# A change to a kernel

A Trainium2 kernel in Tile for eight cores. Each change is traced through the code before it is run; then its result is given, and at the end why.

## The inputs

From the reference program:

~~~python
D_MODEL = 1024
BATCH = 1
SEQ = 2048
DEPTH = 1
CHUNK = 64
GMLP_BLOCK = 128
SB_QBLOCK = 128
MIX_WIDTH = D_MODEL
WIDTH_A = MIX_WIDTH // 2
WIDTH_B = MIX_WIDTH - WIDTH_A
HEAD_DIM = 64
HEADS_A = WIDTH_A // HEAD_DIM
HEADS_B = WIDTH_B // HEAD_DIM
IN_WIDTH = 3 * WIDTH_A + 4 * WIDTH_B
DEEPNORM_ALPHA = (2 * DEPTH) ** 0.25
DEEPNORM_BETA = (8 * DEPTH) ** -0.25
LN_EPS = 1e-5
kernel_name = "hybrid_gmlp_stickbreaking_deepnorm_adaln"
_first_inputs = setup_float32
_narrow_inputs = setup_float32
_drawn_inputs = setup_float32
def setup_float32(seed: int = 0) -> dict:
    key = jax.random.key(0)
    ks = jax.random.split(key, 12)
    f32 = jnp.float32
    x = jax.random.normal(ks[0], (BATCH, SEQ, D_MODEL), f32)
    c = jax.random.normal(ks[1], (BATCH, D_MODEL), f32)
    w_ada = jax.random.normal(ks[2], (DEPTH, D_MODEL, 3 * D_MODEL), f32) * (0.1 * D_MODEL ** -0.5)
    b_ada = jax.random.normal(ks[3], (DEPTH, 3 * D_MODEL), f32) * 0.02
    w_in = jax.random.normal(ks[4], (DEPTH, D_MODEL, IN_WIDTH), f32) * D_MODEL ** -0.5
    ln_v_g = 1.0 + 0.02 * jax.random.normal(ks[5], (DEPTH, WIDTH_A), f32)
    ln_v_b = 0.02 * jax.random.normal(ks[6], (DEPTH, WIDTH_A), f32)
    w_spatial = jax.random.normal(ks[7], (DEPTH, HEADS_A, GMLP_BLOCK, GMLP_BLOCK), f32) * GMLP_BLOCK ** -0.5
    b_spatial = 1.0 + 0.02 * jax.random.normal(ks[8], (DEPTH, HEADS_A, GMLP_BLOCK), f32)
    w_out = jax.random.normal(ks[9], (DEPTH, MIX_WIDTH, D_MODEL), f32) * (MIX_WIDTH ** -0.5 * DEEPNORM_BETA)
    ln_g = 1.0 + 0.02 * jax.random.normal(ks[10], (DEPTH, D_MODEL), f32)
    ln_b = 0.02 * jax.random.normal(ks[11], (DEPTH, D_MODEL), f32)
    return {"x": x, "c": c, "w_ada": w_ada, "b_ada": b_ada, "w_in": w_in,
            "ln_v_g": ln_v_g, "ln_v_b": ln_v_b, "w_spatial": w_spatial, "b_spatial": b_spatial,
            "w_out": w_out, "ln_g": ln_g, "ln_b": ln_b}
def setup_float32(seed=0):
    import zlib
    import numpy as np
    out = dict(_first_inputs(seed))
    spreads = {}
    factors = {'b_ada': 4.771,
     'ln_v_g': 8.0,
     'ln_v_b': 8.0,
     'b_spatial': 8.0,
     'ln_g': 2.923,
     'ln_b': 2.83}
    for name, (base, spread) in spreads.items():
        noise = np.random.default_rng([zlib.crc32(name.encode()), seed]).standard_normal(out[name].shape)
        drawn = base * np.exp(spread * noise) if base else spread * noise
        out[name] = __import__('jax').numpy.asarray(drawn.astype(out[name].dtype))
    for name, factor in factors.items():
        out[name] = (out[name] * factor).astype(out[name].dtype)
    return out
def setup_float32(seed=0):
    out = dict(_narrow_inputs(seed))
    wider = {'ln_v_g': 6.09, 'ln_v_b': 5.61, 'b_spatial': 5.46, 'ln_g': 3.28, 'ln_b': 3.29}
    for name, times in wider.items():
        mean = out[name].mean()
        out[name] = (mean + times * (out[name] - mean)).astype(out[name].dtype)
    return out
def setup_float32(seed=0):
    import zlib
    import numpy as np
    out = dict(_drawn_inputs(seed))
    spreads = {}
    factors = {}
    for name, (base, spread) in spreads.items():
        noise = np.random.default_rng([zlib.crc32(name.encode()), seed]).standard_normal(out[name].shape)
        drawn = base * np.exp(spread * noise) if base else spread * noise
        out[name] = __import__('jax').numpy.asarray(drawn.astype(out[name].dtype))
    for name, factor in factors.items():
        out[name] = (out[name] * factor).astype(out[name].dtype)
    return out
def setup_inputs():
    return {k: jnp.asarray(v).astype(jnp.bfloat16) for k, v in setup_float32(0).items()}
~~~

## The kernel

This version passes the check below.

~~~python
import concourse.bass as bass
import concourse.tile as tile
from concourse import mybir
BF = mybir.dt.bfloat16
F32 = mybir.dt.float32
I32 = mybir.dt.int32
AF = mybir.ActivationFunctionType
OP = mybir.AluOpType
AX = mybir.AxisListType
ET = mybir.EngineType
GROUPS = [list(range(8))]
ALPHA = 2.0 ** 0.25
ALPHA_HI = 1.1875
EPS = 1e-5
def input_shard_spec():
    ax = ("core_a", "core_b", "hbm")
    return {
        "w_ada": (None, None, ax),
        "b_ada": (None, ax),
        "ln_v_g": (None, ax),
        "ln_v_b": (None, ax),
        "w_spatial": (None, ax, None, None),
        "b_spatial": (None, ax, None),
    }
def rsqrt(nc, pool, var, n, tag):
    ve = pool.tile([128, n], F32, name=f"ve_{tag}")
    nc.vector.tensor_scalar(ve[:], var, 0.0, EPS, OP.max, OP.add)
    sh = pool.tile([128, n], I32, name=f"sh_{tag}")
    nc.vector.tensor_scalar(sh[:], ve[:].bitcast(I32), 1, None, OP.arith_shift_right)
    y = pool.tile([128, n], F32, name=f"y_{tag}")
    nc.vector.tensor_scalar(y[:].bitcast(I32), sh[:], -1.0, float(0x5F3759DF), OP.mult, OP.add)
    t = pool.tile([128, n], F32, name=f"t_{tag}")
    for _ in range(2):
        nc.vector.tensor_tensor(t[:], y[:], y[:], OP.mult)
        nc.vector.tensor_tensor(t[:], t[:], ve[:], OP.mult)
        nc.vector.tensor_scalar(t[:], t[:], -0.5, 1.5, OP.mult, OP.add)
        nc.vector.tensor_tensor(y[:], y[:], t[:], OP.mult)
    return y
def kernel(tc: tile.TileContext, ins: dict, outs: list) -> None:
    nc = tc.nc
    with (
        tc.sbuf_pool(name="const", bufs=1) as cp,
        tc.sbuf_pool(name="work", bufs=3) as wp,
        tc.psum_pool(name="ps", bufs=1) as pp,
        tc.manual_schedule(engines={ET.PE, ET.Activation, ET.DVE}),
    ):
        body(tc, nc, ins, outs, cp, wp, pp)
def body(tc, nc, ins, outs, cp, wp, pp):
    out = outs[0]
    mm = nc.tensor.matmul
    dve = nc.vector
    act = nc.scalar
    pid = nc.partition_id()
    x = ins["x"][0]
    w_in = ins["w_in"][0]
    w_out = ins["w_out"][0]
    early = tc.sbuf_pool(name="early", bufs=1)
    ep = early.__enter__()
    crow = cp.tile([8, 128], BF, name="crow")
    bada = cp.tile([3, 128], BF, name="bada")
    wada = ep.tile([128, 8, 384], BF, name="wada")
    nc.sync.dma_start(out=crow[:], in_=ins["c"][0].rearrange("(k p) -> k p", p=128))
    nc.sync.dma_start(out=bada[:], in_=ins["b_ada"][0].rearrange("(j p) -> j p", p=128))
    nc.sync.dma_start(out=wada[:], in_=ins["w_ada"][0].rearrange("(k p) n -> p k n", p=128))
    wt = ep.tile([128, 8, 448], BF, name="wt")
    w_in_v = w_in.rearrange("(k p) n -> p k n", p=128)
    def load_w(i, sec):
        return nc.sync.dma_start(out=wt[:, :, i * 64 : (i + 1) * 64], in_=w_in_v[:, :, bass.ds(pid * 64 + sec * 512, 64)])
    xs = ep.tile([128, 16, 1024], BF, name="xs")
    def load_x(t):
        return nc.sync.dma_start(out=xs[:, t : t + 2, :], in_=x[t * 128 : (t + 2) * 128, :].rearrange("(t p) d -> p t d", p=128))
    load_x(0)
    load_w(0, 3)
    load_w(1, 4)
    load_x(2)
    ident = cp.tile([128, 128], BF, name="ident")
    nc.gpsimd.memset(ident[:], 0.0)
    nc.gpsimd.affine_select(out=ident[:], in_=ident[:], pattern=[[-1, 128]], compare_op=OP.not_equal,
                            fill=1.0, base=0, channel_multiplier=1)
    ones = cp.tile([128, 128], BF, name="ones")
    dve.memset(ones[:], 1.0)
    kT = cp.tile([128, 2048], BF, name="kT")
    qT = cp.tile([128, 2048], BF, name="qT")
    dve.memset(kT[64:128, :], 0.0)
    dve.memset(qT[64:128, :], 0.0)
    vpad = cp.tile([128, 16, 128], BF, name="vpad")
    dve.memset(vpad[:, :, 0:64], 0.0)
    ptc = pp.tile([128, 8], BF, name="ptc", tag="misc", bufs=1)
    nc.tensor.transpose(ptc[:], crow[:], ident[:8, :8])
    cT = cp.tile([128, 8], BF, name="cT")
    dve.tensor_copy(cT[:], ptc[:])
    pm = pp.tile([128, 3], F32, name="pm", tag="misc", bufs=1)
    for j in range(3):
        mm(pm[:, j : j + 1], bada[:], ident[:3, j : j + 1], start=True, stop=False)
        for k in range(8):
            mm(pm[:, j : j + 1], wada[:, k, j * 128 : (j + 1) * 128], cT[:, k : k + 1], start=False, stop=(k == 7))
    modr = cp.tile([128, 3], F32, name="modr")
    gate_inst = dve.tensor_copy(modr[:], pm[:])
    modall = cp.tile([128, 8, 3], F32, name="modall")
    with tc.collective(replica_groups=GROUPS, shared_outs=[modall[:]], sems=1) as cc:
        inc = cc.remote_dma_broadcast_einops(modall[:], modr[:], remote_sem=cc.sems[0], repeat="R p f -> S p R f")
        cc.wait_inc(cc.sems[0], inc, acquire=[modall[:]])
    modf = modall[:].rearrange("p r f -> p (r f)")
    late_loads = [load_x(4), load_x(6), load_x(8), load_x(10), load_x(12), load_x(14)]
    late_loads += [load_w(4, 0), load_w(5, 1), load_w(6, 5), load_w(2, 2), load_w(3, 6)]
    for ld in late_loads:
        tc.add_manual_dep(ld.ins, gate_inst.ins.name, mybir.DependencyInfo(mybir.DependencyClass.Sync, mybir.DependencyReason.DATA), reason="queue order")
    lnvg = cp.tile([128, 64], BF, name="lnvg")
    lnvb = cp.tile([128, 64], BF, name="lnvb")
    wsp = cp.tile([128, 128], BF, name="wsp")
    bsp = cp.tile([128, 1], BF, name="bsp")
    nc.sync.dma_start(out=lnvg[:], in_=ins["ln_v_g"][0].partition_broadcast(128))
    nc.sync.dma_start(out=lnvb[:], in_=ins["ln_v_b"][0].partition_broadcast(128))
    nc.sync.dma_start(out=wsp[:], in_=ins["w_spatial"][0, 0])
    nc.sync.dma_start(out=bsp[:], in_=ins["b_spatial"][0, 0].rearrange("(p o) -> p o", o=1))
    wo = cp.tile([128, 8, 1024], BF, name="wo")
    nc.sync.dma_start(out=wo[0:64], in_=w_out[0:512, :].rearrange("(h p) n -> p h n", p=64))
    nc.sync.dma_start(out=wo[64:128], in_=w_out[512:1024, :].rearrange("(h p) n -> p h n", p=64))
    xr = cp.tile([128, 2, 1024], BF, name="xr")
    for c in range(4):
        nc.sync.dma_start(out=xr[(c % 2) * 64 : (c % 2) * 64 + 64, c // 2, :], in_=x[bass.ds(pid * 64 + c * 512, 64), :])
    lng = cp.tile([128, 512], BF, name="lng")
    lnb = cp.tile([128, 512], BF, name="lnb")
    for nh in range(2):
        for dst, nm in ((lng, "ln_g"), (lnb, "ln_b")):
            nc.sync.dma_start(out=dst[nh * 64 : nh * 64 + 64, :], in_=ins[nm][0, nh * 512 : (nh + 1) * 512].partition_broadcast(64))
    cs = cp.tile([128, 16, 128], BF, name="cs")
    nc.gpsimd.memset(cs[:, :, 0:64], 0.0)
    nc.gpsimd.memset(cs[:, :, 64:128], 1.0)
    for b in (64, 96):
        v = cs[:, :, b : b + 32]
        nc.gpsimd.affine_select(out=v, in_=v, pattern=[[1, 16], [-1, 32]], compare_op=OP.is_gt, fill=0.0, base=0, channel_multiplier=0)
    for b in (64, 96):
        v = kT[b : b + 16, :].rearrange("p (t f) -> p t f", f=128)
        nc.gpsimd.affine_select(out=v, in_=v, pattern=[[-1, 16], [0, 128]], compare_op=OP.not_equal,
                                fill=-1.0, base=0, channel_multiplier=1)
    tri = cp.tile([128, 128], BF, name="tri")
    nc.gpsimd.memset(tri[:], -1.0)
    nc.gpsimd.affine_select(out=tri[:], in_=tri[:], pattern=[[-1, 128]], compare_op=OP.is_ge,
                            fill=0.0, base=0, channel_multiplier=1)
    vcap = cp.tile([128, 128], BF, name="vcap")
    nc.gpsimd.memset(vcap[:], 3.0e38)
    nc.gpsimd.affine_select(out=vcap[:], in_=vcap[:], pattern=[[1, 128]], compare_op=OP.is_gt,
                            fill=0.0, base=0, channel_multiplier=-1)
    onesc = cp.tile([128, 128], BF, name="onesc")
    nc.gpsimd.memset(onesc[:], 1.0 / 128.0)
    ida = []
    for i, val in enumerate((ALPHA_HI, ALPHA - ALPHA_HI)):
        a = cp.tile([128, 128], BF, name=f"ida{i}")
        nc.gpsimd.tensor_scalar(a[:], ident[:], val, None, OP.mult)
        ida.append(a)
    pair = cp.tile([128, 128], F32, name="pair")
    nc.gpsimd.memset(pair[:], 0.0)
    for base in (0, 64, -64):
        nc.gpsimd.affine_select(out=pair[:], in_=pair[:], pattern=[[-1, 128]], compare_op=OP.not_equal,
                                fill=0.5, base=base, channel_multiplier=1)
    xT = cp.tile([128, 8, 2048], BF, name="xT")
    def tr(t):
        px = pp.tile([128, 8, 128], BF, name="px", tag="px", bufs=2)
        for k in range(8):
            nc.tensor.transpose(px[:, k, :], xs[:, t, k * 128 : (k + 1) * 128], ident[:])
        dst = xT[:, :, t * 128 : (t + 1) * 128]
        if t % 2 == 0:
            dve.tensor_copy(dst, px[:])
        else:
            act.copy(dst, px[:])
    for t in range(6):
        tr(t)
    shT = cp.tile([128, 8], BF, name="shT")
    sc1 = cp.tile([128, 8], F32, name="sc1")
    dve.tensor_scalar(sc1[:], modf[:, 8:16], 1.0, None, OP.add)
    dve.tensor_copy(shT[:], modf[:, 0:8])
    ws = cp.tile([128, 8, 448], BF, name="ws")
    def scale_w(lo, hi, eng):
        for k in range(8):
            eng.tensor_scalar(ws[:, k, lo:hi], wt[:, k, lo:hi], sc1[:, k : k + 1], None, OP.mult)
    scale_w(0, 128, dve)
    colb = cp.tile([128, 2], F32, name="colb")
    def col_bias(g, f):
        pb = pp.tile([128, 1], F32, name="pb", tag="misc", bufs=1)
        for k in range(8):
            mm(pb[:], wt[:, k, g * 128 : (g + 1) * 128], shT[:, k : k + 1], start=(k == 0), stop=(k == 7))
        dve.tensor_copy(colb[:, g : g + 1], pb[:])
    zs = cp.tile([128, 2048], BF, name="zs")
    ug = cp.tile([128, 16, 128], BF, name="ug")
    fill = []
    def add(cost, f):
        fill.append((cost, f))
    def unit_col(c, g):
        cols = slice(c * 512, (c + 1) * 512)
        p = [None]
        def step(k):
            def f():
                if k == 0:
                    p[0] = pp.tile([128, 512], F32, name="pcol", tag="pp", bufs=2)
                mm(p[0][:], ws[:, k, g * 128 : (g + 1) * 128], xT[:, k, cols], start=(k == 0), stop=(k == 7))
                if k == 7:
                    if g == 0:
                        dve.tensor_scalar(qT[0:64, cols], p[0][0:64, :], colb[0:64, 0:1], 0.125, OP.add, OP.mult)
                        dve.tensor_scalar(kT[0:64, cols], p[0][64:128, :], colb[64:128, 0:1], None, OP.add)
                    else:
                        dve.tensor_scalar(zs[:, cols], p[0][:], colb[:, 1:2], 0.5, OP.add, OP.mult)
            return f
        for k in range(8):
            add(512, step(k))
    rowb = cp.tile([128, 192], BF, name="rowb")
    def unit_row(t):
        p = [None]
        def step(j, k):
            def f():
                if j == 0 and k == 0:
                    p[0] = pp.tile([128, 2, 192], F32, name="prow", tag="pp", bufs=2)
                mm(p[0][:, j, :], xT[:, k, (t + j) * 128 : (t + j + 1) * 128], ws[:, k, 256:448], start=(k == 0), stop=False)
                if k == 7:
                    mm(p[0][:, j, :], onesc[:], rowb[:], start=False, stop=True)
                    if j == 1:
                        dve.tensor_copy(ug[:, t : t + 2, :], p[0][:, :, 0:128])
                        dve.tensor_copy(vpad[:, t : t + 2, 64:128], p[0][:, :, 128:192])
            return f
        for j in range(2):
            for k in range(8):
                add(192, step(j, k))
    def bias_rows():
        scale_w(256, 448, dve)
        shB = ep.tile([128, 8, 128], BF, name="shB")
        dve.tensor_copy(shB[:], shT[:].unsqueeze(2).to_broadcast([128, 8, 128]))
        pbr = pp.tile([128, 192], F32, name="pbr", tag="misc", bufs=1)
        for k in range(8):
            mm(pbr[:], shB[:, k, :], wt[:, k, 256:448], start=(k == 0), stop=(k == 7))
        dve.tensor_copy(rowb[:], pbr[:])
    def bias_z():
        scale_w(128, 256, dve)
        col_bias(1, None)
    lp = [None]
    L = {}
    def late_loads2():
        early.__exit__(None, None, None)
        late = tc.sbuf_pool(name="late", bufs=1, reuse_waits="tile")
        lp[0] = late.__enter__()
        L["pool"] = late
        dg = lp[0].tile([128, 8, 128], BF, name="dg")
        for j in range(8):
            nc.gpsimd.tensor_scalar(dg[:, j, :], ident[:], modf[:, 16 + j : 17 + j], None, OP.mult)
        gb = lp[0].tile([128, 1024], BF, name="gb")
        for n in range(2):
            pg = pp.tile([128, 512], F32, name="pg", tag="misc", bufs=1)
            mm(pg[:], ones[:], dg[:, n * 4 : n * 4 + 4, :], start=True, stop=True)
            dve.tensor_scalar(gb[:, n * 512 : (n + 1) * 512], pg[:], 1.0, None, OP.add)
        L["gb"] = gb
        L.update(wog=wo, xr=xr, lng=lng, lnb=lnb)
    def scale_wo(i):
        h, s = i // 2, slice((i % 2) * 512, (i % 2) * 512 + 512)
        dve.tensor_tensor(wo[:, h, s], wo[:, h, s], L["gb"][:, s], OP.mult)
    mixT = cp.tile([128, 2048], BF, name="mixT")
    def gmlp_a():
        l = lp[0]
        act.activation(ug[:, :, 64:128], ug[:, :, 64:128], AF.Gelu_apprx_tanh)
        act.activation(ug[:, :, 0:64], ug[:, :, 0:64], AF.Gelu_apprx_tanh)
        va = ug[:, :, 64:128]
        st = l.tile([128, 2, 16], F32, name="st")
        sqf = l.tile([128, 16, 64], F32, name="sqf")
        dve.tensor_reduce(st[:, 0, :], va, AX.X, OP.add)
        dve.tensor_tensor(sqf[:], va, va, OP.mult)
        dve.tensor_reduce(st[:, 1, :], sqf[:], AX.X, OP.add)
        stall = l.tile([128, 8, 32], F32, name="stall")
        with tc.collective(replica_groups=GROUPS, shared_outs=[stall[:]], sems=1) as cc:
            inc = cc.remote_dma_broadcast_einops(stall[:], st[:].rearrange("p a b -> p (a b)"), remote_sem=cc.sems[0],
                                                 repeat="R p f -> S p R f")
            cc.wait_inc(cc.sems[0], inc, acquire=[stall[:]])
        L["stall"] = stall
    def gmlp_b():
        l = lp[0]
        stall = L["stall"]
        va = ug[:, :, 64:128]
        tot = l.tile([128, 32], F32, name="tot")
        dve.tensor_reduce(tot[:], stall[:].rearrange("p r f -> p f r"), AX.X, OP.add)
        dve.tensor_scalar(tot[:], tot[:], 1.0 / 512.0, None, OP.mult)
        mu = tot[:, 0:16]
        var = l.tile([128, 16], F32, name="var")
        dve.tensor_tensor(var[:], mu, mu, OP.mult)
        dve.tensor_tensor(var[:], tot[:, 16:32], var[:], OP.subtract)
        rstd = rsqrt(nc, l, var[:], 16, "v")
        vh = l.tile([128, 16, 64], F32, name="vh")
        vhb = l.tile([128, 16, 64], BF, name="vhb")
        B3 = [128, 16, 64]
        dve.tensor_tensor(vh[:], va, mu.unsqueeze(2).to_broadcast(B3), OP.subtract)
        dve.tensor_tensor(vh[:], vh[:], rstd[:].unsqueeze(2).to_broadcast(B3), OP.mult)
        dve.tensor_tensor(vh[:], vh[:], lnvg[:].unsqueeze(1).to_broadcast(B3), OP.mult)
        dve.tensor_tensor(vhb[:], vh[:], lnvb[:].unsqueeze(1).to_broadcast(B3), OP.add)
        L["vhb"] = vhb
        nc.gpsimd.memset(wsp[0:64, 64:128], 0.0)
        bspf = l.tile([128, 1], F32, name="bspf")
        nc.gpsimd.tensor_copy(bspf[:], bsp[:])
        L["bspf"] = bspf
        L["wspT"] = l.tile([128, 128], BF, name="wspT")
        L["pgate"] = l.tile([128, 16, 64], BF, name="pgate")
    def gmlp_w():
        pw = pp.tile([128, 128], BF, name="pw", tag="misc", bufs=1)
        nc.tensor.transpose(pw[:], wsp[:], ident[:])
        dve.tensor_copy(L["wspT"][:], pw[:])
    def gmlp_mix(h):
        pg_ = L["pgate"]
        pmx = pp.tile([128, 8, 64], F32, name="pmx", tag="px", bufs=2)
        mm(pmx[:], L["wspT"][:], L["vhb"][:, h * 8 : (h + 1) * 8, :], start=True, stop=True)
        dve.scalar_tensor_tensor(pg_[:, h * 8 : (h + 1) * 8, :], pmx[:], L["bspf"][:], ug[:, h * 8 : (h + 1) * 8, 0:64],
                                 OP.add, OP.mult)
    def gmlp_t(h):
        pg_ = L["pgate"]
        pt = pp.tile([64, 8, 128], BF, name="pt", tag="px", bufs=2)
        for j in range(8):
            nc.tensor.transpose(pt[:, j, :], pg_[:, h * 8 + j, :], ident[:])
        cols = slice(h * 1024, (h + 1) * 1024)
        dve.tensor_tensor(mixT[0:64, cols], pt[:].rearrange("p a b -> p (a b)"), zs[0:64, cols], OP.mult)
    def silu(c):
        cols = slice(c * 512, (c + 1) * 512)
        th = wp.tile([128, 512], F32, name="th", bufs=2)
        act.activation(th[:], zs[:, cols], AF.Tanh)
        dve.scalar_tensor_tensor(zs[:, cols], th[:], 1.0, zs[:, cols], OP.add, OP.mult)
    col_bias(0, None)
    unit_col(0, 0)
    for _, f in fill:
        f()
    fill.clear()
    for c in range(1, 4):
        for t in range(4 * c, 4 * c + 4):
            if t >= 6:
                add(1024, lambda t=t: tr(t))
        unit_col(c, 0)
    add(1536, bias_rows)
    for t in range(0, 16, 2):
        unit_row(t)
    add(0, bias_z)
    add(0, late_loads2)
    add(0, gmlp_a)
    for c in range(4):
        unit_col(c, 1)
    total = sum(c for c, _ in fill)
    sps = {}
    pcs = {}
    def colsum(c, t, first, last):
        off = max(0, t - 4 * c) * 128
        if first:
            pcs[c] = pp.tile([128, 512], F32, name="pc", tag=("pc", "misc")[0], bufs=1)
        mm(pcs[c][:, off:], cs[:, t, :], sps[c, t][:], start=first, stop=last)
        if last:
            pc = pcs[c]
            cols = slice(c * 512, (c + 1) * 512)
            dve.tensor_copy(qT[64:96, cols], pc[64:96, :])
            hi = wp.tile([128, 512], BF, name="hi", bufs=2)
            dve.tensor_copy(hi[96:128, :], pc[96:128, :])
            dve.tensor_tensor(qT[96:128, cols], pc[96:128, :], hi[96:128, :], OP.subtract)
    def order(c):
        return [*range(4 * c, 4 * c + 4), *range(0, 4 * c)]
    blocks = [(c, t) for c in range(4) for t in order(c)]
    done = 0.0
    pend = []
    nwo = 0
    for i, (c, t) in enumerate(blocks):
        off = max(0, t - 4 * c) * 128
        pz = pp.tile([128, 512], F32, name="pzA", tag="pz", bufs=2)
        mm(pz[:, off:], kT[:, t * 128 : (t + 1) * 128], qT[:, c * 512 + off : (c + 1) * 512], start=True, stop=True)
        sp = cp.tile([128, 512 - off], BF, name=f"sp_{c}_{t}")
        sps[c, t] = sp
        act.activation(sp[:], pz[:, off:], AF.Softplus)
        if t >= 4 * c:
            nc.gpsimd.affine_select(out=sp[:, 0:128], in_=sp[:, 0:128], pattern=[[1, 128]], compare_op=OP.is_gt,
                                    fill=0.0, base=0, channel_multiplier=-1)
        pend.append((c, t, t == 4 * c, t == order(c)[-1]))
        goal = total * (i + 1) / len(blocks)
        while fill and done < goal:
            cost, f = fill.pop(0)
            f()
            done += cost
        if "gb" in L and nwo < 16:
            scale_wo(nwo)
            nwo += 1
        if len(pend) > 2:
            colsum(*pend.pop(0))
    for _, f in fill:
        f()
    for p in pend:
        colsum(*p)
    while nwo < 16:
        scale_wo(nwo)
        nwo += 1
    gmlp_b()
    gmlp_w()
    pzn = [0]
    pos = {}
    posn = [0]
    def av(c, t, w, off, first, last):
        if first:
            posn[0] += 1
            pos[c] = pp.tile([128, 512], F32, name="po", tag=("pc", "misc")[posn[0] % 2], bufs=1)
        mm(pos[c][:, off:], vpad[:, t, :], w[:, off:], start=first, stop=last)
        if last:
            cols = slice(c * 512, (c + 1) * 512)
            dve.tensor_tensor(mixT[64:128, cols], pos[c][64:128, :], zs[64:128, cols], OP.mult)
            a2a(c)
    recvs = {}
    def a2a(c):
        recv = lp[0].tile([128, 8, 64], BF, name=f"recv{c}")
        recvs[c] = recv
        src = mixT[:, c * 512 : (c + 1) * 512].rearrange("p (s f) -> p s f", f=64)
        with tc.collective(replica_groups=GROUPS, shared_outs=[recv[:]], sems=1) as cc:
            inc = cc.remote_dma_broadcast_einops(recv[:], src, remote_sem=cc.sems[0], rearrange="R p S f -> S p R f")
            cc.wait_inc(cc.sems[0], inc, acquire=[recv[:]])
    pys = {}
    def residual(c):
        py = pp.tile([128, 512], F32, name="py", tag="px", bufs=2)
        pys[c] = py
        for nh in range(2):
            for i in range(2):
                mm(py[nh * 64 : nh * 64 + 64, :], ida[i][:, (c % 2) * 64 : (c % 2) * 64 + 64], L["xr"][:, c // 2, nh * 512 : (nh + 1) * 512],
                   start=(i == 0), stop=False)
    def outproj(c):
        py = pys[c]
        l = lp[0]
        for h in range(8):
            for nh in range(2):
                mm(py[nh * 64 : nh * 64 + 64, :], recvs[c][:, h, :], L["wog"][:, h, nh * 512 : (nh + 1) * 512], start=False, stop=(h == 7))
        bst = l.tile([128, 6], F32, name=f"bst{c}")
        mv = l.tile([128, 2], F32, name=f"mv{c}")
        dve.bn_stats(bst[:], py[:])
        dve.bn_aggr(mv[:], bst[:])
        dve.scalar_tensor_tensor(mv[:, 1:2], mv[:, 0:1], mv[:, 0:1], mv[:, 1:2], OP.mult, OP.add)
        L["mv", c] = mv
    def norm(c):
        l = lp[0]
        py = pys[c]
        ps = pp.tile([128, 2], F32, name="pst", tag="px", bufs=2)
        mm(ps[:], pair[:], L["mv", c][:], start=True, stop=True)
        me = l.tile([128, 2], F32, name=f"me{c}")
        dve.tensor_copy(me[:], ps[:])
        t1 = l.tile([128, 512], F32, name="t1", bufs=2)
        dve.scalar_tensor_tensor(t1[:], py[:], me[:, 0:1], L["lng"][:], OP.subtract, OP.mult)
        var = l.tile([128, 1], F32, name=f"var{c}")
        dve.tensor_tensor(var[:], me[:, 0:1], me[:, 0:1], OP.mult)
        dve.tensor_tensor(var[:], me[:, 1:2], var[:], OP.subtract)
        rs = rsqrt(nc, l, var[:], 1, f"o{c}")
        y = l.tile([128, 512], BF, name="yo", bufs=2)
        dve.scalar_tensor_tensor(y[:], t1[:], rs[:], L["lnb"][:], OP.mult, OP.add)
        yall = l.tile([128, 8, 512], BF, name="yall", bufs=2)
        with tc.collective(replica_groups=GROUPS, shared_outs=[yall[:]], sems=1) as cc:
            inc = cc.remote_dma_broadcast_einops(yall[:], y[:], remote_sem=cc.sems[0], repeat="R p f -> S p R f")
            cc.wait_inc(cc.sems[0], inc, acquire=[yall[:]])
        for nh in range(2):
            nc.sync.dma_start(
                out=out[0, c * 512 : (c + 1) * 512, nh * 512 : (nh + 1) * 512].rearrange("(r p) n -> p r n", p=64),
                in_=yall[nh * 64 : nh * 64 + 64],
            )
    border = [2, 3, 0, 1]
    bl = [(c, t) for c in border for t in order(c)]
    events = {0: [lambda: silu(2)], 1: [lambda: silu(3)], 2: [lambda: silu(0)], 3: [lambda: silu(1)],
              4: [lambda: gmlp_mix(0)], 5: [lambda: gmlp_mix(1)], 7: [lambda: gmlp_t(1)], 8: [lambda: gmlp_t(0)],
              18: [lambda: residual(2)],
              22: [lambda: outproj(2)], 26: [lambda: norm(2)],
              35: [lambda: residual(3)], 37: [lambda: outproj(3)], 39: [lambda: norm(3)]}
    pend = []
    for i, (c, t) in enumerate(bl):
        off = max(0, t - 4 * c) * 128
        pzn[0] += 1
        pz = pp.tile([128, 512], F32, name="pzB", tag=("pz", "pp")[pzn[0] % 2], bufs=2)
        mm(pz[:, off:], kT[:, t * 128 : (t + 1) * 128], qT[:, c * 512 + off : (c + 1) * 512], start=True, stop=False)
        mm(pz[:, off:], tri[:], sps[c, t][:], start=False, stop=True)
        w = wp.tile([128, 512], BF, name="w", bufs=4)
        act.activation(w[:, off:], pz[:, off:], AF.Exp)
        if t >= 4 * c:
            dve.tensor_tensor(w[:, off : off + 128], w[:, off : off + 128], vcap[:], OP.min)
        pend.append((c, t, w, off, t == 4 * c, t == order(c)[-1]))
        if len(pend) > 3:
            av(*pend.pop(0))
        for e in events.get(i, ()):
            e()
    for p in pend:
        av(*p)
    for c in (0, 1):
        residual(c)
        outproj(c)
        norm(c)
    L["pool"].__exit__(None, None, None)
~~~

## The check

Each version is built for the chip and then run in the instruction-level simulator with its race detector on. The run must end, and the outputs must be finite and agree with the reference within bounds. A version can fail by a data race, a semaphore race, a deadlock, NaN or inf, wrong values, a read of memory that it has not written, or a refusal by the build. The simulator fills memory that was never written with NaN and refuses most reads of bytes that still belong to an earlier tile. Tile gives a tile its slot at its first write; tiles of one tag take their slots in the order in which the code first writes them, while other ready work may be reordered; a deadlock over slots is found when the kernel is built.

## Change 1, to the kernel above

~~~diff
--- before.py
+++ after.py
@@ -42,7 +42,7 @@
         tc.sbuf_pool(name="const", bufs=1) as cp,
         tc.sbuf_pool(name="work", bufs=3) as wp,
         tc.psum_pool(name="ps", bufs=1) as pp,
-        tc.manual_schedule(engines={ET.PE, ET.Activation, ET.DVE}),
+        tc.manual_schedule(engines={ET.PE, ET.Activation, ET.DVE, ET.SP}),
     ):
         body(tc, nc, ins, outs, cp, wp, pp)
 def body(tc, nc, ins, outs, cp, wp, pp):
@@ -233,20 +233,21 @@
         col_bias(1, None)
     lp = [None]
     L = {}
+    def gate_rows():
+        dg = ep.tile([128, 8, 128], BF, name="dg")
+        for j in range(8):
+            dve.tensor_scalar(dg[:, j, :], ident[:], modf[:, 16 + j : 17 + j], None, OP.mult)
+        gb = cp.tile([128, 1024], BF, name="gb")
+        for n in range(2):
+            pg = pp.tile([128, 512], F32, name="pg", tag="misc", bufs=1)
+            mm(pg[:], ones[:], dg[:, n * 4 : n * 4 + 4, :], start=True, stop=True)
+            dve.tensor_scalar(gb[:, n * 512 : (n + 1) * 512], pg[:], 1.0, None, OP.add)
+        L["gb"] = gb
     def late_loads2():
         early.__exit__(None, None, None)
         late = tc.sbuf_pool(name="late", bufs=1, reuse_waits="tile")
         lp[0] = late.__enter__()
         L["pool"] = late
-        dg = lp[0].tile([128, 8, 128], BF, name="dg")
-        for j in range(8):
-            nc.gpsimd.tensor_scalar(dg[:, j, :], ident[:], modf[:, 16 + j : 17 + j], None, OP.mult)
-        gb = lp[0].tile([128, 1024], BF, name="gb")
-        for n in range(2):
-            pg = pp.tile([128, 512], F32, name="pg", tag="misc", bufs=1)
-            mm(pg[:], ones[:], dg[:, n * 4 : n * 4 + 4, :], start=True, stop=True)
-            dve.tensor_scalar(gb[:, n * 512 : (n + 1) * 512], pg[:], 1.0, None, OP.add)
-        L["gb"] = gb
         L.update(wog=wo, xr=xr, lng=lng, lnb=lnb)
     def scale_wo(i):
         h, s = i // 2, slice((i % 2) * 512, (i % 2) * 512 + 512)
@@ -267,6 +268,12 @@
             inc = cc.remote_dma_broadcast_einops(stall[:], st[:].rearrange("p a b -> p (a b)"), remote_sem=cc.sems[0],
                                                  repeat="R p f -> S p R f")
             cc.wait_inc(cc.sems[0], inc, acquire=[stall[:]])
+        nc.gpsimd.memset(wsp[0:64, 64:128], 0.0)
+        bspf = l.tile([128, 1], F32, name="bspf")
+        nc.gpsimd.tensor_copy(bspf[:], bsp[:])
+        L["bspf"] = bspf
+        L["wspT"] = l.tile([128, 128], BF, name="wspT")
+        L["pgate"] = l.tile([128, 16, 64], BF, name="pgate")
         L["stall"] = stall
     def gmlp_b():
         l = lp[0]
@@ -288,12 +295,6 @@
         dve.tensor_tensor(vh[:], vh[:], lnvg[:].unsqueeze(1).to_broadcast(B3), OP.mult)
         dve.tensor_tensor(vhb[:], vh[:], lnvb[:].unsqueeze(1).to_broadcast(B3), OP.add)
         L["vhb"] = vhb
-        nc.gpsimd.memset(wsp[0:64, 64:128], 0.0)
-        bspf = l.tile([128, 1], F32, name="bspf")
-        nc.gpsimd.tensor_copy(bspf[:], bsp[:])
-        L["bspf"] = bspf
-        L["wspT"] = l.tile([128, 128], BF, name="wspT")
-        L["pgate"] = l.tile([128, 16, 64], BF, name="pgate")
     def gmlp_w():
         pw = pp.tile([128, 128], BF, name="pw", tag="misc", bufs=1)
         nc.tensor.transpose(pw[:], wsp[:], ident[:])
@@ -321,11 +322,17 @@
     for _, f in fill:
         f()
     fill.clear()
+    for t in range(6, 8):
+        add(1024, lambda t=t: tr(t))
     for c in range(1, 4):
-        for t in range(4 * c, 4 * c + 4):
-            if t >= 6:
-                add(1024, lambda t=t: tr(t))
         unit_col(c, 0)
+        if c < 3:
+            mms = fill[-8:]
+            del fill[-8:]
+            for j in range(4):
+                add(1024, lambda t=4 * c + 4 + j: tr(t))
+                fill.extend(mms[2 * j : 2 * j + 2])
+    add(1024, gate_rows)
     add(1536, bias_rows)
     for t in range(0, 16, 2):
         unit_row(t)
@@ -351,7 +358,7 @@
             dve.tensor_tensor(qT[96:128, cols], pc[96:128, :], hi[96:128, :], OP.subtract)
     def order(c):
         return [*range(4 * c, 4 * c + 4), *range(0, 4 * c)]
-    blocks = [(c, t) for c in range(4) for t in order(c)]
+    blocks = [(c, t) for c in (0, 1, 3, 2) for t in order(c)]
     done = 0.0
     pend = []
     nwo = 0
@@ -363,18 +370,17 @@
         sps[c, t] = sp
         act.activation(sp[:], pz[:, off:], AF.Softplus)
         if t >= 4 * c:
-            nc.gpsimd.affine_select(out=sp[:, 0:128], in_=sp[:, 0:128], pattern=[[1, 128]], compare_op=OP.is_gt,
-                                    fill=0.0, base=0, channel_multiplier=-1)
+            dve.tensor_tensor(sp[:, 0:128], sp[:, 0:128], vcap[:], OP.min)
         pend.append((c, t, t == 4 * c, t == order(c)[-1]))
         goal = total * (i + 1) / len(blocks)
         while fill and done < goal:
             cost, f = fill.pop(0)
             f()
             done += cost
-        if "gb" in L and nwo < 16:
+        if i >= 20 and nwo < 16:
             scale_wo(nwo)
             nwo += 1
-        if len(pend) > 2:
+        if len(pend) > 3:
             colsum(*pend.pop(0))
     for _, f in fill:
         f()
@@ -383,7 +389,6 @@
     while nwo < 16:
         scale_wo(nwo)
         nwo += 1
-    gmlp_b()
     gmlp_w()
     pzn = [0]
     pos = {}
@@ -449,13 +454,12 @@
                 out=out[0, c * 512 : (c + 1) * 512, nh * 512 : (nh + 1) * 512].rearrange("(r p) n -> p r n", p=64),
                 in_=yall[nh * 64 : nh * 64 + 64],
             )
-    border = [2, 3, 0, 1]
+    border = [3, 2, 0, 1]
     bl = [(c, t) for c in border for t in order(c)]
-    events = {0: [lambda: silu(2)], 1: [lambda: silu(3)], 2: [lambda: silu(0)], 3: [lambda: silu(1)],
-              4: [lambda: gmlp_mix(0)], 5: [lambda: gmlp_mix(1)], 7: [lambda: gmlp_t(1)], 8: [lambda: gmlp_t(0)],
-              18: [lambda: residual(2)],
-              22: [lambda: outproj(2)], 26: [lambda: norm(2)],
-              35: [lambda: residual(3)], 37: [lambda: outproj(3)], 39: [lambda: norm(3)]}
+    events = {0: [lambda: silu(3)], 1: [lambda: silu(2)], 2: [lambda: silu(0)], 3: [lambda: silu(1)],
+              5: [gmlp_b], 9: [lambda: gmlp_mix(1)], 10: [lambda: gmlp_mix(0)], 12: [lambda: gmlp_t(1)], 13: [lambda: gmlp_t(0)],
+              24: [lambda: residual(3)], 26: [lambda: outproj(3)], 29: [lambda: norm(3)],
+              36: [lambda: residual(2)], 37: [lambda: outproj(2)], 39: [lambda: norm(2)]}
     pend = []
     for i, (c, t) in enumerate(bl):
         off = max(0, t - 4 * c) * 128
~~~

### Trace

1. Hunks, in order.
 - `manual_schedule` gains `ET.SP`, so the DMA queue on SP runs in program order.
 - `gate_rows` is new. `dg` moves to `ep` and its eight multiplies move to DVE; `gb` moves to `cp`; `pg` keeps tag "misc".
 - In `gmlp_a`/`gmlp_b`, the `wsp` memset, `bspf`, `wspT` and `pgate` move into `gmlp_a`.
 - The fill list changes: tr(6), tr(7) come first, then `unit_col(1,0)` and `unit_col(2,0)` are interleaved with the next chunk's transposes, and `gate_rows` is added.
 - `blocks` runs c in (0, 1, 3, 2). The softplus mask becomes a DVE `min` with `vcap`. `scale_wo` is gated by `i >= 20`. The pend depth becomes 3.
 - `gmlp_b()` becomes an event; `border` becomes [3, 2, 0, 1]; events are renumbered.

2. SP in program order. The late loads wait on `gate_inst`, a DVE copy fed by `crow`, `bada` and `wada`, all issued earlier on SP. The later constant loads have fresh `cp` slots. Output stores follow each `yall` wait in the order norm(3), norm(2), norm(0), norm(1), which is the emission order of their producers. No cycle shows in these lines.

3. `gate_rows` operands. `ident` is bf16 in SBUF, `modf[:, 16 + j : 17 + j]` is a [128, 1] F32 scalar, and `dg` is bf16 in SBUF; DVE may take all of them. `modall` is acquired before. `dg` lives in `early`, which closes in `late_loads2`; `gate_rows` precedes that in the list. The matmul writes 512 F32 columns, one bank. Space: `early` grows by 2 KiB and `cp` by 2 KiB, both small against the rest.

4. Moved `gmlp_a` lines. `wsp` and `bsp` were loaded long before. `gmlp_w` reads `wsp` after the memset and writes `L["wspT"]`, a handle that `gmlp_a` now creates. `L["bspf"]` exists before gmlp_mix. These close on `L["bspf"] = bspf` inside `gmlp_a`, which runs before the second phase.

5. Are the transposes early enough for each unit_col? `unit_col(1,0)` reads `xT` columns 512 to 1023, that is t = 4 to 7; tr(0) to tr(5) ran earlier and tr(6), tr(7) lead the list. `unit_col(2,0)` needs t = 8 to 11, interleaved into c = 1. `unit_col(3,0)` needs t = 12 to 15, interleaved into c = 2. The lambda binds `t=4 * c + 4 + j`, so late binding is no issue. This side holds.

6. Is each unit_col finished before a block reads its result? The drain is paced by `goal = total * (i + 1) / len(blocks)`. There are 4 + 8 + 16 + 12 = 40 blocks. Total:
 - transposes 6 to 15: 10 × 1024 = 10240
 - unit_col(1..3, 0): 3 × 8 × 512 = 12288
 - gate_rows 1024, bias_rows 1536
 - unit_row: 8 × 16 × 192 = 24576
 - unit_col(0..3, 1): 16384
 - sum: 66048.
 Each block advances the goal by 1651.2.

7. First trips, by hand. The list begins tr6, tr7, tr8, mm0, mm1, tr9, mm2, mm3, tr10, mm4, mm5, tr11, mm6, mm7.
 - i = 0, goal 1651.2: tr6, tr7; done 2048.
 - i = 1, goal 3302.4: tr8 (3072), mm0 (3584).
 - i = 2, goal 4953.6: mm1 (4096), tr9 (5120).
 - i = 3, goal 6604.8: mm2 (5632), mm3 (6144), tr10 (7168).
 Blocks 0 to 3 are c = 0, whose q and k were drained before the loop by `for _, f in fill: f()`.

8. Trip i = 4 is (c, t) = (1, 4), off = 0. It emits `mm(pz[:, off:], kT[:, t * 128 : (t + 1) * 128], qT[:, c * 512 + off : (c + 1) * 512], ...)` with kT columns 512 to 639 and qT columns 512 to 1023, all 128 partitions, before that trip's own drain. The writes to rows 0 to 63 of those columns stand only in `if k == 7`: `dve.tensor_scalar(qT[0:64, cols], ...)` and `dve.tensor_scalar(kT[0:64, cols], ...)`. Step 7 closes at cumulative cost 10240; 7168 has been drained and mm4 to mm7 are still in the list.

9. Does anything else write those bytes? `dve.memset(kT[64:128, :], 0.0)` and `dve.memset(qT[64:128, :], 0.0)` cover the upper half only; the `affine_select` on kT covers partitions 64 to 79 and 96 to 111. The drained `unit_col(0, 0)` wrote columns 0 to 511. So rows 0 to 63 of the operands are unwritten when the matmul is emitted. Dependencies follow program order, so the later DVE write becomes a write-after-read and waits for this matmul; PE and DVE are also under manual schedule. No schedule puts the write first.

10. Did the earlier order meet the deadline? It needed 2048 + 4096 = 6144 before i = 4, and 4/40 of 65024 is 6502.4, so step 7 had been emitted. Interleaving tr8 to tr11 moved the requirement to 10240 and broke that margin. A second shortfall appears at i = 12, now c = 3: the goal after i = 11 is 19814.4, drained to 19968 (18432 plus three matmuls), while `unit_col(3,0)` ends at 22528. Blocks with t = 12 read unwritten kT and qT columns too.

11. Remaining places. The mask: softplus is non-negative, and `vcap` is 3.0e38 above the diagonal and 0 elsewhere, so `min` keeps or zeroes as before. `scale_wo` at i = 20: the goal after i = 19 is 33024, past gate_rows at 23552, so `gb` exists. Colsum with depth 3 writes qT rows 64 to 127 of a chunk only after that chunk's last block. Events: `gmlp_b` at 5 precedes mix at 9 and 10; gmlp_t at 12 and 13 precedes a2a(3), whose last `av` pops at i = 18; outproj(3) is at 26. a2a(2) pops at i = 30, before outproj(2) at 37. Tag "px" holds at most `py` and `pst` together. Nothing further opens.

12. Weighing. The fault met first is the matmul of block (1, 4), certain on every schedule: its contraction rows 0 to 63 of kT and qT hold no written data. The simulator has NaN there, so NaN in `pz` and the softplus would be the consequence if the read itself were let through; the cause and earliest event is the read of unwritten SBUF. The forecast is a failure by a read of memory never written, with NaN as the alternative label.

Verdict before the run: it reads memory that it has not written, or goes out of bounds (chance of passing: 3 in 100).

### Result

The version read memory that it had not written, or went out of bounds.

~~~text
concourse.bass_interp.WorkerFailure: Worker process crashed during simulation: 1 (exit code 1), 2 (exit code 1), 3 (exit code 1), 4 (exit code 1), 5 (exit code 1), 6 (exit code 1), 7 (exit code 1), 8 (exit code 1)
Worker 1 raised RuntimeError: Attempt to read data for sbuf tensor kT_134 (id: 13) accessed memory that's partially uninitialized
(The other workers' errors are in this exception's `raised`, and on stderr.)
~~~

## Trying a fix

Step 8 found it: `kT_134` is `kT`, whose rows 0 to 63 block (1, 4) reads before unit_col(1, 0) writes them. The repair must drain 10240 before i = 4 and, for step 10's second place, 22528 before i = 12; a floor on `goal` supplies both.

~~~diff
--- before.py
+++ after.py
@@ -373,5 +373,5 @@
             dve.tensor_tensor(sp[:, 0:128], sp[:, 0:128], vcap[:], OP.min)
         pend.append((c, t, t == 4 * c, t == order(c)[-1]))
-        goal = total * (i + 1) / len(blocks)
+        goal = max(total * (i + 1) / len(blocks), min(2560 * (i + 1), 22528))
         while fill and done < goal:
             cost, f = fill.pop(0)
~~~

The floor is 10240 after i = 3 and 22528 from i = 8, so each chunk's q and k are emitted before its blocks. The interleaving, block order and later events stay. No tile is added, and every PSUM tag still frees its slot in earlier program lines. The remaining risk is a second fault behind the first, in the SP order or the moved `gmlp_b`, which the crashed simulation never reached; no line points to one. Chance of passing: 88 in 100.

The patched version passed the check.

The run confirms that the floor cures the read, at both places; the patched version was not run on a chip. It drains somewhat earlier than needed: 22528 is reached at i = 8, though block (3, 12) comes at i = 12, and trips 9 to 12 drain nothing, so the even spread is given up there. Both floor numbers are fixed by hand and need redoing when costs change. No run tested the other hunks alone.

## Why change 1 failed

The deciding rule, that a matmul's read of never-written SBUF bytes is refused, comes from the message; the order comes from the code. Before the change nothing but pacing protected these lines: no line tied a block to the unit that writes its operands. A later write of the same bytes only waits behind the read. By the code, a chip would multiply whatever those rows held, so its scores would be wrong (not run).

The trace in hindsight. Steps 6 to 9 decided it, and their numbers recount exactly, as does step 10's old margin. Step 10's second shortfall is real and slightly wider: 21504 is drained after i = 12, so block (3, 13) also precedes the unit's end at 22528. It comes from the block order, not from the interleaving: `unit_col(3, 0)` ends at 22528 in the old list too, but there chunk 3's blocks began at i = 24. The patched version has neither shortfall. The result settles that the simulator refuses the read itself, before any NaN can spread, as step 12 expected. The pass also leaves no checker complaint about the moved gate, mask and SP lines.

To carry over. When work from a cost-paced fill list is interleaved or reordered, or the blocks that read its results are, add up the cost through each producer's last step and compare it with what has been drained before the first block that reads its output.
